# A change to a kernel

A Trainium2 kernel in raw Bass. Each change is traced through the code before it is run; then its result is given, and at the end why.

## The inputs

From the reference program:

~~~python
D_MODEL = 1024
BATCH = 1
SEQ = 512
DEPTH = 1
GRID_W = 64
F32 = jnp.float32
EPS = 1e-6
HY_WIDTH = D_MODEL // 4
NA_HEAD_DIM = 64
NA_WIDTH = D_MODEL // 2
NA_HEADS = NA_WIDTH // NA_HEAD_DIM
POOL_WIDTH = D_MODEL // 4
POOL_WINDOWS = (2, 4, 8, 16)
POOL_GROUPS = len(POOL_WINDOWS)
POOL_GROUP_DIM = POOL_WIDTH // POOL_GROUPS
IN_WIDTH = 3 * HY_WIDTH + 3 * NA_WIDTH + POOL_WIDTH
SHORT_CONV = 3
FILTER_EMB = 33
FILTER_BANDS = (FILTER_EMB - 1) // 2
FILTER_HIDDEN = 64
DECAY_FAST = 0.3
DECAY_SLOW = 1.5
DECAY_TARGET = 1e-2
NA_KH_MAX = 8
NA_KW = 16
N_EXPERTS = 16
EC_CAPACITY = 2
EXPERT_FF = 2 * D_MODEL
PLE_DIM = 256
GDN_HEADS = 4
GDN_DK = 128
GDN_DV = 128
CONV_WIDTH = 4
MLSTM_HEADS = 4
MLSTM_DQK = 64
MLSTM_DV = 128
CHUNK = 64
D_FF = -(-(8 * D_MODEL) // (3 * 256)) * 256
GDN_QK = GDN_HEADS * GDN_DK
GDN_V = GDN_HEADS * GDN_DV
ML_QK = MLSTM_HEADS * MLSTM_DQK
ML_V = MLSTM_HEADS * MLSTM_DV
CONV_CH = 2 * GDN_QK + GDN_V
NORM_EPS = 1e-6
def setup_inputs(seed=0):
    out = dict(first_inputs(seed))
    for name, value in second_inputs(seed + 1).items():
        if name != "x":
            out[name + "_2"] = value
    return out
def setup_inputs(seed=0):
    import zlib
    import numpy as np
    out = dict(_drawn_inputs(seed))
    spreads = {}
    factors = {'hy_short_b': 2.855,
     'hy_f_b1': 2.999,
     'hy_f_b2': 3.029,
     'hy_f_freq': 4.141,
     'na_rpb': 3.772,
     'mix_norm_g': 2.669,
     'norm2_g': 4.101,
     'gdn_norm_2': 4.219,
     'ml_i_bias_2': 200.0,
     'ml_norm_2': 3.859,
     'g_ple_2': 136.068,
     'g_ffn_2': 2.78}
    for name, (base, spread) in spreads.items():
        noise = np.random.default_rng([zlib.crc32(name.encode()), seed]).standard_normal(out[name].shape)
        drawn = base * np.exp(spread * noise) if base else spread * noise
        out[name] = __import__('jax').numpy.asarray(drawn.astype(out[name].dtype))
    for name, factor in factors.items():
        out[name] = (out[name] * factor).astype(out[name].dtype)
    return out
~~~

## The kernel

This version passes the check below. Parts that the changes do not touch are left out, as marked.

~~~python
from contextlib import ExitStack
import numpy as np
import concourse.bass as bass
from concourse import mybir
F32 = mybir.dt.float32
F32R = mybir.dt.float32r
ACT = mybir.ActivationFunctionType
ALU = mybir.AluOpType
AX = mybir.AxisListType
P = 128
D = 1024
L = 512
NT = L // P
KD = D // P
EPS = 1e-6
HY, NAW, PW = D // 4, D // 2, D // 4
NH, HD = 8, 64
# ... lines 18 to 22 left out
NKEY = KC * ROWS
# ... lines 24 to 31 left out
GH, DK = 4, 128
# ... lines 33 to 40 left out
R = 4
WCH = 2048
MSLOT = 4096
N_IN1, N_OUT1 = 10, 4
N_QKV, N_ASIDE, N_SG, N_BR = 12, 12, 16, 4
U_GATES = 4
U_MV = N_QKV + 1
# ... lines 48 to 60 left out
C_PG = C_PLE + N_PLE
# ... lines 62 to 83 left out
N_ROW = 656
SHARED = {
    "pe_tiles": (("proj_filled", 20), ("s_filled", 8), ("out1_filled", 8), ("w_filled", 4), ("vn_filled", 4), ("mb_filled", 4)),
    "pe_turns": (("pt_filled", 16), ("l2_filled", 8), ("gb_filled", 4), ("oa_filled", 4), ("ms_filled", 4), ("ple_filled", 8)),
    "pe_parts": (("pv_filled", 8), ("kk_filled", 4), ("sk_filled", 3), ("mo_filled", 4)),
    "dve_tiles": (("conv_done", 6), ("s_made", 8), ("out1_added", 8), ("cv_done", 12), ("l2_done", 8), ("vn_made", 4), ("br_used", 16), ("out2_added", 8), ("down_added", 8), ("pg_added", 8)),
    "dve_parts": (("proj_scaled", 6), ("neg_made", 8), ("xg_made", 4), ("prep_done", 4), ("ob_made", 16)),
    "act_tiles": (("proj_copied", 6), ("p_made", 32), ("qk_copied", 12), ("l2_sq", 8), ("w_made", 4), ("oa_made", 4), ("me_made", 4), ("oT_made", 8), ("pw_made", 8), ("pg_copied", 8)),
    "dve_variances": (("var1_made", 1), ("hvar_made", 2), ("nvar_made", 1), ("n2var_made", 1),
        ("ovar_made", 2)),
    "act_roots": (("sd1_made", 1), ("hsd_made", 2), ("nsd_made", 1), ("n2sd_made", 1), ("osd_made", 2)),
    "act_squares": (("xhi_made", 8), ("xsq_made", 4), ("psq_made", 2), ("nsq_made", 4), ("n2sq_made", 4), ("osq_made", 2), ("mixhi_made", 8)),
    "dve_squares": (("xlo_made", 8), ("hsq_made", 2), ("oTlo_made", 8), ("mixlo_made", 8)),
    "act_steps": (("decay_made", 4), ("fh_made", 2), ("va_copied", 7), ("z_copied", 4), ("pmix_copied", 2), ("rs_made", 8),
        ("ot_copied", 4), ("h2_first", 1), ("lg_exp", 1), ("h2_made", 3), ("gates_copied", 1), ("beta_made", 1), ("glog_made", 1), ("eg_made", 1),
# ... lines 99 to 113 left out
def program(nc, A, out):
    ctx = ExitStack()
    with ctx:
        arena_at = -(-nc.sbuf_base // 32) * 32
        arena = ctx.enter_context(nc.sbuf_tensor("arena", [P, 53200], F32))
        bank = [ctx.enter_context(nc.psum_tensor(f"bank{i}", [P, 512], F32)) for i in range(6)]
# ... lines 120 to 123 left out
        def S(name):
            sem = SHARED_AT[name][0] if name in SHARED_AT else name
            if sem not in named:
                named[sem] = ctx.enter_context(nc.semaphore(sem))
            return named[sem]
        def nth(name, n):
            return SHARED_AT[name][1] + n if name in SHARED_AT else n
# ... lines 131 to 138 left out
        def rounded(name, start, n):
            return nc.alloc_sbuf_tensor_at(name, [P, n], F32R, offset=arena_at + 4 * start)[:, :]
        x_res = view(0, NT, D)
        hT = view(4096, KD, L)
        ident = view(8192, P)
        ones = view(8320, P)
        utri = view(8448, P)
# ... lines 146 to 151 left out
        B = 11024 + WCH * R
# ... lines 153 to 202 left out
        bias = view(B + 27648, 3, NH * NKEY)
# ... lines 204 to 241 left out
        qkv = view(B + 4096, 12, L)
        gzT = view(B + 10240, 4, L)
        moT = view(B + 12288, 4, L)
# ... lines 245 to 247 left out
        GS = B + 19472
# ... lines 249 to 251 left out
        beta = view(GS + 256, NT, 4)
        gg = view(GS + 272, NT, 4)
        lf = view(GS + 288, NT, 4)
        ip = view(GS + 304, NT, 4)
        gc = view(GS + 320, NT, 4)
        eg = view(GS + 336, NT, 4)
        ebg = view(GS + 352, NT, 4)
# ... lines 259 to 263 left out
        T0 = B + 20480
        def tmp(i, n=1):
            return view(T0 + 512 * i, 512 * n)
# ... lines 267 to 273 left out
            def wait(self, n=None):
                self.eng.wait_ge(S(self.name), self.n if n is None else n)
# ... lines 276 to 296 left out
        blk = grow[:, 0:7 * P].rearrange("p (l c) -> p l c", c=P)
        maT = view(T0, 4, 512)
# ... lines 299 to 305 left out
        moff = [tmp(20), tmp(21)]
        xw = [tmp(22), tmp(23)]
        tin = view(0, 4, 512)
        tit = view(2048, 4, 512)
        wneg = view(B + 8192, 4, 512)
        vnew = [tmp(20), tmp(21)]
        state = tmp(22)
        egl = gsm[:, 0:16]
# ... lines 314 to 320 stand in the diff
        mvbank = [bank[5], bank[7], bank[0], bank[1]]
        l2bank = [bank[4], bank[6]]
        hhi = [rounded(f"input_rounded{k}", 4096 + 512 * k, L) for k in range(KD)]
        wlo = [rounded(f"weight_rest{i}", 11024 + WCH * i, WCH) for i in range(R)]
        def unit_chunk(j):
            return C_RING + (j - U_RING) // 2
        def unit_raw(j):
# ... lines 328 to 333 stand in the diff
        ahi = [rounded(f"hidden_rounded{k}", B + 512 * k if k < 8 else B + 13312 + 512 * k, L) for k in range(NFT)]
        fsilu = [view(B + 16384 + 512 * i, 512) for i in range(2)]
# ... lines 336 to 359 left out
        def norm_squares(act, norm, ready, step):
            for i in range(NT + 1):
# ... lines 362 to 367 left out
                if i:
                    act.wait_ge(S("norm_var"), NT * norm + i)
                    v = nstat[norm][:, i - 1:i]
                    act.activation(v, v, ACT.Sqrt).then_inc(S("norm_sd"), 1)
        def norm_var(dve, norm, i):
            dve.wait_ge(S("norm_sq"), NT * norm + i + 1)
            v = nstat[norm][:, i:i + 1]
            dve.tensor_scalar(v, v, 1.0 / D, EPS, ALU.mult, ALU.add).then_inc(S("norm_var"), 1)
# ... lines 376 to 391 left out
        def split_turn_act(act, norm, gain):
            for k in range(KD):
                act.wait_ge(S("norm_turned"), KD * (norm - N3) + k + 1)
                act.activation(hhi[k], bank[6 + k % 2][:, :], ACT.Copy, scale=col(gain, k)).then_inc(S("norm_ta"), 1)
        def split_turn_dve(dve, norm, gain):
            for k in range(KD):
                dve.wait_ge(S("norm_ta"), KD * (norm - N3) + k + 1)
                dve.scalar_tensor_tensor(out=hlo[k], in0=bank[6 + k % 2][:, :], scalar=col(gain, k),
                                         in1=hhi[k], op0=ALU.mult, op1=ALU.subtract).then_inc(S("norm_tv"), 1)
# ... lines 401 to 409 left out
        def second_pool(pool):
            pool.wait_ge(S("y_part"), NP * NFC)
            pool.memset(mv.rearrange("p i (h d) -> p (i h) d", d=129)[:, :, 128:129], 1.0).then_inc(S("mv_one"), 1)
# ... lines 413 to 433 stand in the diff
                    mm(b, wh[:, k, :], chlo[k], start=False, stop=False)
                    last = mm(b, wh[:, k, :], hhi[k], start=False, stop=k == KD - 1)
                if ks[-1] == KD - 1:
                    last.then_inc(S("unit_done"), 1)
# ... lines 438 to 450 stand in the diff
                for j in range(2):
                    pe.wait_ge(S("ulo_made"), j + 1)
                    wl = unit_lo(j).rearrange("p (k n) -> p k n", n=P)
                    for k in range(KD):
                        last = mm(bank[j][:, :], wl[:, k, :], hhi[k], start=False, stop=k == KD - 1)
                    last.then_inc(S("unit_done"), 1)
            def value_half(s, q):
# ... lines 458 to 464 stand in the diff
                    mm(b, chlo[k][:, t], wh, start=k == 0, stop=False)
                    mm(b, hhi[k][:, t], wl, start=False, stop=False)
                    last = mm(b, hhi[k][:, t], wh, start=False, stop=k == KD - 1)
                    if k == KD - 1 and i < NT - 1:
                        last.then_inc(S("mv_filled"), 1)
                if q == 1:
                    last.then_inc(S("unit_done"), 1)
            def aside(j):
                v, half = j // 2, j % 2
                if half == 0:
                    if v >= 2:
                        pe.wait_ge(S("aside_out"), v - 1)
                    elif v == 0:
                        pe.wait_ge(S("l2_sd"), 8)
# ... lines 479 to 484 stand in the diff
            for i in range(NT):
                last = mm(bank[7][:, P * i:P * i + P], r13[:, i:i + 1].to_broadcast([P, P]), ident, start=True, stop=True)
# ... lines 487 to 489 left out
            for u in range(4, N_QKV):
                pe.wait_ge(S("cv_done"), nth("cv_done", u - 3))
                unit_products(qkv_unit(u), bank[u % 4][:, :])
                if u == 4:
                    pe.wait_ge(S("gates_copied"), nth("gates_copied", 1))
# ... lines 495 to 521 stand in the diff
                    pe.wait_ge(S("mv_copied"), NT)
                for h in range(4):
                    mm(hv(bank[0], h), gg[:, n, h:h + 1].to_broadcast([P, P]), utri, start=True, stop=True)
# ... lines 525 to 527 left out
                for h in range(4):
                    mm(hv(bank[2], h), qkv[:, 4 + h, t], qkv[:, h, t], start=True, stop=True)
                for h in range(4):
                    last = mm(hv(bank[3], h), qkv[:, 4 + h, t], qkv[:, 4 + h, t], start=True, stop=True)
# ... lines 532 to 537 stand in the diff
                for j in range(3 if n < 3 else 1):
                    aside(2 + 3 * n + j)
            for n in range(4):
                pe.wait_ge(S("tt_made"), n + 1)
                if n == 0:
                    pe.wait_ge(S("prep_done"), nth("prep_done", 4))
                if n >= 2:
                    pe.wait_ge(S("t_made"), n - 1)
# ... lines 546 to 548 left out
            def x_of(u):
                n = u % 4
                pe.wait_ge(S("moff_made"), u + 1)
                pe.wait_ge(S("t_made"), u - 3)
# ... lines 553 to 556 left out
                last.then_inc(S("x_filled"), 1)
            x_of(4)
            for u in range(4, 28):
# ... lines 560 to 563 left out
                if u >= 6:
                    pe.wait_ge(S("tt_made"), u - 1)
# ... lines 566 to 570 left out
                if u < 24:
                    pe.wait_ge(S("tt_made"), u + 1)
                    pe.wait_ge(S("t_made"), u - 1)
# ... lines 574 to 581 left out
            for n in range(4):
                pe.wait_ge(S("tt_made"), 25 + n)
                if n == 0:
                    pe.wait_ge(S("aside_out"), N_ASIDE)
                if n:
                    pe.wait_ge(S("w_made"), nth("w_made", n))
# ... lines 588 to 590 left out
            pe.wait_ge(S("w_made"), nth("w_made", 4))
            pe.wait_ge(S("st_made"), 1)
            for n in range(4):
# ... lines 594 to 599 left out
                pe.wait_ge(S("vn_made"), nth("vn_made", n + 1))
                if n >= 2:
                    pe.wait_ge(S("oa_made"), nth("oa_made", n - 1))
# ... lines 603 to 611 left out
            pe.wait_ge(S("gg_made"), 4)
            pe.wait_ge(S("oa_made"), nth("oa_made", 4))
# ... lines 614 to 652 left out
            for br in range(2):
# ... lines 654 to 667 left out
                for f in range(8 * br, 8 * br + 8):
# ... lines 669 to 673 left out
                    wh = bhi[c % 2].rearrange("p (k n) -> p k n", n=512)
# ... lines 675 to 683 left out
            for j in range(4):
                n, kk = divmod(j, 2)
                pe.wait_ge(S("blo_made"), nth("blo_made", 4 + j + 1))
                wh = bhi[j % 2].rearrange("p (k n) -> p k n", n=512)
# ... lines 688 to 702 left out
            pe.wait_ge(S("out2_added"), nth("out2_added", 8))
            norm_turn_pe(pe, turn, N4)
            def up_tile(c, parts, f2, done):
                for which in range(2):
                    pe.wait_ge(S("wlo_made"), parts + which)
                    wh = whi[(c + which) % R].rearrange("p (k n) -> p k n", n=256)
# ... lines 709 to 725 left out
            for n in range(2):
                for d in range(6):
# ... lines 728 to 732 left out
                    wh = whi[c % R].rearrange("p (k n) -> p k n", n=512)
# ... lines 734 to 745 left out
            pe.wait_ge(S("down_added"), nth("down_added", 4))
            wait_chunk(pe, C_PLE)
            w = slot(C_PLE).rearrange("p (k n) -> p k n", n=1024)
            for u in range(8):
                i, n = u // 2, u % 2
                if u >= 4:
                    pe.wait_ge(S("pw_made"), nth("pw_made", u - 3))
# ... lines 753 to 756 left out
            pe.wait_ge(S("pw_made"), nth("pw_made", 8))
            norm_turn_pe(pe, turn, N5)
            pe.wait_ge(S("down_added"), nth("down_added", 8))
            for i in range(NT):
                t = slice(P * i, P * i + P)
                for n in range(2):
                    u = 2 * i + n
                    if u >= 4:
                        pe.wait_ge(S("pg_copied"), nth("pg_copied", u - 3))
                    for k in range(KD):
# ... lines 767 to 769 left out
                        wh = whi[(C_PG + j) % R].rearrange("p (k n) -> p k n", n=512)
# ... lines 771 to 776 left out
        def second_dve(dve, own):
            stt = dve.scalar_tensor_tensor
            tt = dve.tensor_tensor
            ts = dve.tensor_scalar
# ... lines 781 to 787 stand in the diff
                    .then_inc(S("norm_tv"), 1)
            rest_unit(0)
            rest_unit(1)
            dve.wait_ge(S("gfirst_in"), 16)
# ... lines 792 to 797 stand in the diff
            own(ts(veps, r1b, EPS, None, ALU.mult))
            own.wait()
            dve.wait_ge(S("norm_sq"), NT)
            stt(out=r13, in0=s3, scalar=1.0 / D, in1=veps, op0=ALU.mult, op1=ALU.add).then_inc(S("norm_var"), NT)
# ... lines 802 to 820 stand in the diff
                            op0=ALU.mult, op1=ALU.add))
# ... lines 822 to 829 stand in the diff
                    g3 = bank[6][:, 0:64].rearrange("p (i g) -> p i g", g=16)
                    own(tt(out=gate, in0=g3, in1=r13.unsqueeze(2).to_broadcast([P, NT, 16]), op=ALU.mult))
# ... lines 832 to 836 left out
                    stt(out=gl_, in0=gx, scalar=-1.0, in1=gx, op0=ALU.mult, op1=ALU.max).then_inc(S("gabs_made"), 1)
                if u == 6:
# ... lines 839 to 841 left out
                    stt(out=gg, in0=gg, scalar=-1.0, in1=ea.unsqueeze(1).to_broadcast([P, NT, 4]), op0=ALU.mult,
                        op1=ALU.mult).then_inc(S("gg_made"), 1)
                    stt(out=lf, in0=gx[:, :, 4:8], scalar=0.0, in1=gl_[:, :, 4:8], op0=ALU.min, op1=ALU.subtract)\
# ... lines 845 to 863 stand in the diff
                ps = bank[6 + v % 2][:, :]
                dve.wait_ge(S("unit_done"), U_ASIDE + v + 1)
                if v < 2:
                    last = stt(out=mq[:, v, :], in0=ps, scalar=MQ ** -0.5, in1=rrow, op0=ALU.mult, op1=ALU.mult)
                elif v < 4:
                    last = tt(out=mk[:, v - 2, :], in0=ps, in1=rrow, op=ALU.mult)
                elif v < 8:
                    last = tt(out=gzT[:, v - 4, :], in0=ps, in1=rrow, op=ALU.mult)
                else:
                    last = tt(out=moT[:, v - 8, :], in0=ps, in1=rrow, op=ALU.mult)
                last.then_inc(S("aside_out"), 1)
                rest_unit(U_ASIDE + v + 2)
            def gate_scale(f):
                b = bank[(4 + f % 2) if f < 4 else (7, 2)[f % 2]]
                dve.wait_ge(S("unit_done"), U_SG + f + 1)
                tt(out=sg[f], in0=b[:, :], in1=rrow, op=ALU.mult).then_inc(S("sg_scaled"), 1)
                rest_unit(U_SG + f + 2)
            def h3(v):
                return v.rearrange("p (h c) -> p h c", c=P)
            def per_token(v, n):
# ... lines 884 to 889 stand in the diff
                dve.wait_ge(S("gb_filled"), nth("gb_filled", n + 1))
                own(tt(out=h3(dec), in0=h3(bank[0][:, :]), in1=per_token(gc, n), op=ALU.subtract))
                own(tt(out=edec[:, n, :], in0=h3(bank[0][:, :])[:, :, P - 1], in1=gc[:, n, :], op=ALU.subtract))
# ... lines 893 to 906 left out
                own(tt(out=h3(kbg[:, n, :]), in0=h3(bank[4][:, :]), in1=per_token(ebg, n), op=ALU.mult))
                own(tt(out=h3(kdc[:, n, :]), in0=h3(bank[4][:, :]), in1=per_token(edec, n), op=ALU.mult))
# ... lines 909 to 920 stand in the diff
                tt(out=tit[:, n, :], in0=tit[:, n, :], in1=bank[2 + n % 2][:, :], op=ALU.subtract).then_inc(S("tt_made"), 1)
                if u % 4 == 3:
                    aside_scale(6 + (u - 7) // 4)
            dve.wait_ge(S("w_filled"), nth("w_filled", 4))
            dve.memset(state, 0.0).then_inc(S("st_made"), 1)
            for n in range(4):
                dve.wait_ge(S("vn_filled"), nth("vn_filled", n + 1))
                dve.tensor_copy(vnew[n % 2], bank[7][:, :]).then_inc(S("vn_made"), 1)
# ... lines 929 to 937 left out
            def head_var(br):
# ... lines 939 to 943 left out
                ts(hs, hs, 1.0 / P, EPS, ALU.mult, ALU.add).then_inc(S("ovar_made"), 1)
# ... lines 945 to 956 left out
            def mix_tile(f):
# ... lines 958 to 961 left out
                if f < 8:
                    tt(out=m, in0=sg[f], in1=ps, op=ALU.mult).then_inc(S("br_used"), 1)
                else:
                    own(tt(out=sg[f], in0=sg[f], in1=ps, op=ALU.mult))
                    own.wait()
                    tt(out=m, in0=m, in1=sg[f], op=ALU.add).then_inc(S("br_used"), 1)
# ... lines 968 to 987 left out
            for h in range(MH):
# ... lines 989 to 997 left out
                dve.wait_ge(S("me_made"), nth("me_made", h + 1))
# ... lines 999 to 1074 left out
            for c in range(N_OUT2 // 2):
                for i in range(NT):
                    dve.wait_ge(S("out2_filled"), 4 * c + i + 1)
                    xs = x_res[:, i, 512 * c:512 * c + 512]
                    tt(out=xs, in0=xs, in1=outbank[c][i][:, :], op=ALU.add).then_inc(S("out2_added"), 1)
# ... lines 1080 to 1116 left out
            def add_down(n, i):
                xs = x_res[:, i, 512 * n:512 * n + 512]
                tt(out=xs, in0=xs, in1=bank[4 * (1 - n) + i][:, :], op=ALU.add).then_inc(S("down_added"), 1)
# ... lines 1120 to 1129 left out
            def gate_rests(j):
                dve.wait_ge(S("whi_made"), NFT + 12 + j + 1)
                s = (C_PG + j) % R
                tt(out=wlo[s], in0=slot(C_PG + j), in1=whi[s], op=ALU.subtract).then_inc(S("wlo_made"), 1)
# ... lines 1134 to 1144 left out
            dve.wait_ge(S("pw_made"), nth("pw_made", 8))
            dve.wait_ge(S("pT_in"), 32)
            for i in range(NT):
                for n in range(2):
                    u = 2 * i + n
                    dve.wait_ge(S("pg_copied"), nth("pg_copied", u + 1))
# ... lines 1151 to 1154 left out
                    tt(out=xs, in0=xs, in1=g, op=ALU.add).then_inc(S("pg_added"), 1)
# ... lines 1156 to 1159 left out
        def second_act(act, own):
            fn = act.activation
            def round_unit(j):
                if j >= N_UNITS:
                    return
                if j < U_RING:
                    act.wait_ge(S("first_units_in"), 16)
# ... lines 1167 to 1174 stand in the diff
            def first_square(i):
                act.wait_ge(S("sc_added"), 8 * (NP - 1) + 2 * i + 4)
# ... lines 1177 to 1182 left out
            act.wait_ge(S("gain_made"), 1)
            for k in range(KD):
# ... lines 1185 to 1190 stand in the diff
                    act.wait_ge(S("norm_sq"), i)
                fn(view(T0 + 11264, D), kept[i], ACT.Square, accum_out=stat[:, 316 + i:317 + i])\
                    .then_inc(S("norm_sq"), 1)
            act.wait_ge(S("norm_var"), NT)
            fn(r_both, r_both, ACT.Sqrt).then_inc(S("norm_sd"), NT)
            def keep_tile(i):
                act.wait_ge(S("r_made"), 1)
                fn(kept[i], kept[i], ACT.Copy, scale=r1b[:, i:i + 1]).then_inc(S("x_first"), 1)
# ... lines 1199 to 1219 stand in the diff
                    act.wait_ge(S("rows_in"), 48)
                    own(fn(ea, row("alog"), ACT.Exp))
# ... lines 1222 to 1247 stand in the diff
                act.wait_ge(*((S("mv_filled"), i + 1) if i < NT - 1 else (S("unit_done"), U_MV + 4)))
# ... lines 1249 to 1254 stand in the diff
                    act.wait_ge(S("prep_done"), nth("prep_done", n))
                act.wait_ge(S("dec_ready"), n + 1)
                fn(egb, bank[0][:, :], ACT.Exp).then_inc(S("dec_made"), 1)
                fn(dec, dec, ACT.Exp).then_inc(S("dec_made"), 1)
                fn(edec[:, n, :], edec[:, n, :], ACT.Exp).then_inc(S("dec_made"), 1)
                for v in ((0, 1), (2, 3), (4,), (5,))[n]:
                    round_unit(U_ASIDE + v + 2)
            for n in range(4):
                act.wait_ge(S("t_filled"), n + 1)
                fn(tin[:, n, :], bank[4 + n % 2][:, :], ACT.Copy).then_inc(S("t_made"), 1)
            def x_out(u):
                n = u % 4
                act.wait_ge(S("x_filled"), u - 3)
                if u >= 6:
                    act.wait_ge(S("tc_filled"), u - 5)
                fn(xw[n % 2], bank[n % 2][:, :], ACT.Copy).then_inc(S("x_made"), 1)
            x_out(4)
            for u in range(4, 28):
# ... lines 1273 to 1275 left out
                if u < 24:
                    act.wait_ge(S("t_filled"), u + 1)
                    fn(tin[:, n, :], bank[4 + n % 2][:, :], ACT.Copy).then_inc(S("t_made"), 1)
                if u % 4 == 2:
                    round_unit(U_ASIDE + 6 + (u - 6) // 4 + 2)
            def gate_out(f):
                round_unit(U_SG + f + 2)
                act.wait_ge(S("sg_scaled"), f + 1)
                fn(sg[f], sg[f], ACT.Sigmoid).then_inc(S("sg_made"), 1)
            for n in range(4):
                act.wait_ge(S("w_filled"), nth("w_filled", n + 1))
                fn(wneg[:, n, :], bank[6][:, :], ACT.Copy, scale=-1.0).then_inc(S("w_made"), 1)
# ... lines 1288 to 1298 stand in the diff
                if br:
                    act.wait_ge(S("ob_made"), nth("ob_made", 16))
                    act.wait_ge(S("ovar_made"), nth("ovar_made", 1))
                else:
                    act.wait_ge(S("oa_made"), nth("oa_made", 4))
                fn(view(B + 8192, 2048), (oa, ob)[br].rearrange("p i d -> p (i d)"), ACT.Square).then_inc(S("osq_made"), 1)
            def head_roots(br):
                act.wait_ge(S("ovar_made"), nth("ovar_made", br + 1))
                hs = hstat[:, 16 * br:16 * br + 16]
                fn(hs, hs, ACT.Sqrt).then_inc(S("osd_made"), 1)
            def turned_out(u):
                act.wait_ge(S("oT_gated"), u + 1)
                fn(oThi[u], (gzT, moT)[u // 4][:, u % 4, :], ACT.Copy).then_inc(S("oT_made"), 1)
            def round_branch(j):
                if j == 0:
                    act.wait_ge(S("unit_done"), U_SG + 15)
# ... lines 1315 to 1322 left out
                fn(bhi[j % 2], slot(c), ACT.Copy).then_inc(S("bhi_made"), 1)
            def round_mixed(k):
                act.wait_ge(S("br_used"), nth("br_used", 8 + k + 1))
                fn(mixhi[k], mixed[:, k, :], ACT.Copy).then_inc(S("mixhi_made"), 1)
            for h in range(MH):
                act.wait_ge(S("mx_made"), 4 * h + 4)
                fn(expo, expo, ACT.Exp, scale=-1.0).then_inc(S("me_made"), 1)
# ... lines 1330 to 1349 left out
            act.wait_ge(S("unit_done"), N_UNITS)
# ... lines 1351 to 1360 left out
            def round_weights(c, loads):
                for which in range(2):
                    act.wait_ge(S(f"chunk_in{(c + which) % R}"), loads * 16)
                    fn(whi[(c + which) % R], slot(c + which), ACT.Copy).then_inc(S("whi_made"), 1)
            def up_silu(f2, filled, made):
                act.wait_ge(S("up_filled"), filled)
                act.wait_ge(S("act_made"), made)
                fn(fsilu[f2], bank[f2][:, :], ACT.Silu).then_inc(S("fsilu_made"), 1)
# ... lines 1369 to 1376 left out
            def round_down(n, d):
                j = 6 * n + d
                if n == 0:
                    for k in range(4 * d, min(4 * d + 4, NFT)):
# ... lines 1381 to 1383 left out
                        fn(ahi[k], actT[:, k, :], ACT.Copy).then_inc(S("ahi_made"), 1)
# ... lines 1385 to 1578 left out
        def _(pe):
            mm = nc.tensor.matmul
            turn = nc.tensor.transpose
            def proj(u):
# ... lines 1583 to 1585 left out
                wh = phi[c % 2].rearrange("p (k n) -> p k n", n=256)
# ... lines 1587 to 1928 left out
        def _(dve):
            own = Own(dve, "dve_own")
            stt = dve.scalar_tensor_tensor
# ... lines 1932 to 2407 left out
def tables():
# ... lines 2409 to 2434 left out
    blk = np.zeros((P, 7, P), f)
# ... lines 2436 to 2438 left out
    return dict(blk=blk, cosm=cosm, sinm=sinm, consts=consts.astype(f), invc=inv.reshape(P, 2 * L), mask=mask, pos=pos,
                deltas=deltas, wk=wk, negt=-t[:, 0], iota=np.arange(CAP, dtype=f))
def lay_out(a):
# ... lines 2442 to 2455 left out
    qkv = chunks(np.concatenate([gq, gk, gv], 1), P)
# ... lines 2457 to 2537 left out
~~~

## The check

Each version is built for the chip and then run in the instruction-level simulator with its race detector on. The run must end, and the outputs must be finite and agree with the reference within bounds. A version can fail by a data race, a semaphore race, a deadlock, NaN or inf, wrong values, a read of memory that it has not written, or a refusal by the build. The simulator fills memory that was never written with NaN and refuses most reads of bytes that still belong to an earlier tile.

## Change 1, to the kernel above

~~~diff
--- before.py
+++ after.py
@@ -314,7 +314,8 @@
         hlo = [rounded(f"input_rest{k}", T0 + 512 * k, L) for k in range(KD)]
         chlo = [rounded(f"mix_rest{k}", B + 512 * k, L) for k in range(KD)]
         first_lo = rounded("first_rest_units", T0, WCH)
-        unit_hi = [rounded("unit_rounded0", T0 + 12288, WCH // 2), rounded("unit_rounded1", B + 15360, WCH // 2)]
+        unit_rounded = [rounded("unit_rounded0", T0 + 12288, WCH // 2), rounded("unit_rounded1", B + 15360, WCH // 2),
+                        rounded("unit_rounded2", T0 + 2048, WCH // 2), rounded("unit_rounded3", T0 + 3072, WCH // 2)]
         rrow = view(B + 19968, L)
         gT = view(T0 + 2048, L)
         kept = [view(T0 + 4096 + o, D) for o in (0, 1024, 2048, 5120)]
@@ -328,6 +329,9 @@
             return first_half(view(T0, WCH), j) if j < U_RING else first_half(slot(unit_chunk(j)), j % 2)
         def unit_lo(j):
             return first_half(first_lo, j) if j < U_RING else first_half(wlo[unit_chunk(j) % R], j % 2)
+        unit_after = {2: 6, 3: 7, 4: 8, 5: 9, 6: 10, 8: 11, 9: 12, 10: 13, 11: 14}
+        def unit_hi(j):
+            return unit_rounded[j if j < 4 else j % 2]
         def qkv_unit(u):
             return u if u < U_GATES else u + 1
         whi = [rounded(f"weight_rounded{i}", T0 + 4096 + WCH * i, WCH) for i in range(R)]
@@ -413,21 +417,23 @@
             pool.wait_ge(S("xg_made"), nth("xg_made", NT))
             pool.dma_start(blk, A["blk"]).then_inc(S("gfirst_in"), 16)
             pool.wait_ge(S("gfirst_in"), 32)
-            pool.wait_ge(S("prep_done"), nth("prep_done", 4))
-            for l in range(7):
-                for n in range(4):
-                    u = 4 * l + n
-                    if u >= 2:
-                        pool.wait_ge(S("x_filled" if u - 2 >= 4 else "t_made"), u - 2 - 3 if u - 2 >= 4 else u - 1)
-                    pool.tensor_tensor(out=moff[n % 2].rearrange("p (h c) -> p h c", c=P),
-                                       in0=maT[:, n, :].rearrange("p (h c) -> p h c", c=P),
-                                       in1=blk[:, l, :].unsqueeze(1).to_broadcast([P, 4, P]), op=ALU.mult)\
-                        .then_inc(S("moff_made"), 1)
+            def by_head(v):
+                return v.rearrange("p (h c) -> p h c", c=P)
+            def off_diagonal(out_, n, l):
+                pool.tensor_tensor(out=by_head(out_), in0=by_head(maT[:, n, :]), in1=blk[:, l, :].unsqueeze(1).to_broadcast([P, 4, P]),
+                                   op=ALU.mult).then_inc(S("moff_made"), 1)
+            for n in range(4):
+                pool.wait_ge(S("prep_done"), nth("prep_done", n + 1))
+                off_diagonal(tit[:, n, :], n, 0)
+            for u in range(4, 28):
+                if u >= 6:
+                    pool.wait_ge(S("x_filled"), u - 5)
+                off_diagonal(moff[u % 2], u % 4, u // 4)
         def second_pe(pe, mm, turn):
             def unit_products(j, b, ks=range(KD)):
                 if ks[0] == 0:
                     pe.wait_ge(S("ulo_made"), j + 1)
-                wh = unit_hi[j % 2].rearrange("p (k n) -> p k n", n=P)
+                wh = unit_hi(j).rearrange("p (k n) -> p k n", n=P)
                 wl = unit_lo(j).rearrange("p (k n) -> p k n", n=P)
                 for k in ks:
                     mm(b, wl[:, k, :], hhi[k], start=k == 0, stop=False)
@@ -438,13 +444,13 @@
             def first_pair():
                 for j in range(2):
                     pe.wait_ge(S("uhi_made"), j + 1)
-                    wh = unit_hi[j].rearrange("p (k n) -> p k n", n=P)
+                    wh = unit_hi(j).rearrange("p (k n) -> p k n", n=P)
                     pe.wait_ge(S("norm_tv"), j + 1)
                     for k in range(KD):
                         pe.wait_ge(S("norm_ta"), k + 1)
                         mm(bank[j][:, :], wh[:, k, :], hhi[k], start=k == 0, stop=False)
                 for j in range(2):
-                    wh = unit_hi[j].rearrange("p (k n) -> p k n", n=P)
+                    wh = unit_hi(j).rearrange("p (k n) -> p k n", n=P)
                     for k in range(KD):
                         pe.wait_ge(S("norm_tv"), k + 1)
                         mm(bank[j][:, :], wh[:, k, :], chlo[k], start=False, stop=False)
@@ -458,7 +464,9 @@
                 j, k = U_MV + s, 2 * s + q
                 if q == 0:
                     pe.wait_ge(S("ulo_made"), j + 1)
-                wh = unit_hi[j % 2].rearrange("p (k n) -> p k n", n=512)[:, q, :]
+                    if s == 0:
+                        pe.wait_ge(S("cv_done"), nth("cv_done", 10))
+                wh = unit_hi(j).rearrange("p (k n) -> p k n", n=512)[:, q, :]
                 wl = unit_lo(j).rearrange("p (k n) -> p k n", n=512)[:, q, :]
                 for i in range(NT):
                     b, t = mvbank[i][:, :], slice(P * i, P * i + P)
@@ -479,6 +487,14 @@
                     else:
                         pe.wait_ge(S("mv_copied"), 2)
                 unit_products(U_ASIDE + v, bank[6 + v % 2][:, :], range(4 * half, 4 * half + 4))
+            def l2_sum(t):
+                pe.wait_ge(S("l2_sq"), nth("l2_sq", t + 1))
+                if t >= 2:
+                    pe.wait_ge(S("l2_sd"), t - 1)
+                if t == 1:
+                    pe.wait_ge(S("gc_copied"), 1)
+                    pe.wait_ge(S("eg_made"), nth("eg_made", 1))
+                mm(l2bank[t % 2][:, :], ones, tmp(t % 2), start=True, stop=True).then_inc(S("l2_filled"), 1)
             first_pair()
             unit_products(2, bank[2][:, :])
             pe.wait_ge(S("r_made"), 1)
@@ -495,27 +511,26 @@
                     for i in range(NT):
                         last = turn(bank[6][:, 16 * i:16 * i + 16], gT[0:16, P * i:P * i + P], ident[0:16, 0:16])
                     last.then_inc(S("gates_filled"), 1)
-            pe.wait_ge(S("gg_made"), 2)
-            mm(bank[6][:, 64:80], utri, gg.rearrange("p n h -> p (n h)"), start=True, stop=True).then_inc(S("gc_filled"), 1)
-            for t in range(8):
-                pe.wait_ge(S("l2_sq"), nth("l2_sq", t + 1))
-                if t >= 2:
-                    pe.wait_ge(S("l2_sd"), t - 1)
-                if t == 1:
-                    pe.wait_ge(S("gc_copied"), 1)
-                    pe.wait_ge(S("eg_made"), nth("eg_made", 1))
-                    pe.wait_ge(S("cv_done"), nth("cv_done", 10))
-                mm(l2bank[t % 2][:, :], ones, tmp(t % 2), start=True, stop=True).then_inc(S("l2_filled"), 1)
-                if t:
-                    value_half((t - 1) // 2, (t - 1) % 2)
+                if u == 7:
+                    pe.wait_ge(S("gg_made"), 2)
+                    mm(bank[6][:, 64:80], utri, gg.rearrange("p n h -> p (n h)"), start=True, stop=True)\
+                        .then_inc(S("gc_filled"), 1)
+                if u >= 8:
+                    l2_sum(u - 8)
+            for t in range(4, 8):
+                l2_sum(t)
+                value_half(t - 4, 0)
+                if t < 7:
+                    value_half(t - 4, 1)
             value_half(3, 1)
             aside(0)
             aside(1)
             pe.wait_ge(S("l2_done"), nth("l2_done", 8))
-            pe.wait_ge(S("cv_silu"), 12)
             pe.wait_ge(S("beta_made"), nth("beta_made", 1))
             for n in range(4):
                 t = slice(P * n, P * n + P)
+                if n == 0:
+                    pe.wait_ge(S("cv_silu"), 8)
                 if n:
                     pe.wait_ge(S("prep_done"), nth("prep_done", n))
                 if n == 0:
@@ -532,6 +547,8 @@
                 last.then_inc(S("kk_filled"), 1)
                 for h in range(4):
                     turn(hv(bank[4], h), qkv[:, 4 + h, t], ident)
+                if n == 0:
+                    pe.wait_ge(S("cv_silu"), 12)
                 for h in range(4):
                     last = turn(hv(bank[5], h), qkv[:, 8 + h, t], ident)
                 last.then_inc(S("kv_turned"), 1)
@@ -781,7 +798,7 @@
             def rest_unit(j):
                 if j < N_UNITS:
                     dve.wait_ge(S("uhi_made"), j + 1)
-                    tt(out=unit_lo(j), in0=unit_raw(j), in1=unit_hi[j % 2], op=ALU.subtract).then_inc(S("ulo_made"), 1)
+                    tt(out=unit_lo(j), in0=unit_raw(j), in1=unit_hi(j), op=ALU.subtract).then_inc(S("ulo_made"), 1)
             for k in range(KD):
                 dve.wait_ge(S("norm_ta"), k + 1)
                 stt(out=chlo[k], in0=bank[k][:, :], scalar=gcol[:, k:k + 1], in1=hhi[k], op0=ALU.mult, op1=ALU.subtract)\
@@ -792,6 +809,7 @@
             for i in range(NT):
                 tt(out=kept[i], in0=x_res[:, i, :], in1=grow, op=ALU.mult).then_inc(S("xg_made"), 1)
             s1, s3 = stat[:, 312:316], stat[:, 316:320]
+            rest_unit(2)
             dve.wait_ge(S("first_sq"), NT)
             own(ts(r1b, s1, 1.0 / D, EPS, ALU.mult, ALU.add))
             own.wait()
@@ -802,19 +820,26 @@
             dve.wait_ge(S("norm_sd"), NT)
             dve.reciprocal(r_both, r_both).then_inc(S("r_made"), 1)
             dve.wait_ge(S("r_made"), 1)
-            rest_unit(2)
             rest_unit(3)
+            rest_unit(4)
+            rest_unit(5)
             dve.wait_ge(S("rrow_filled"), 1)
             own(dve.tensor_copy(rrow, bank[7][:, :]))
             own.wait()
             def rb(name):
                 return row(name).unsqueeze(1).to_broadcast([P, NT, 4])
+            def l2_scale(t):
+                dve.wait_ge(S("l2_sd"), t + 1)
+                own(dve.reciprocal(tmp(2 + t % 2), tmp(2 + t % 2)))
+                own.wait()
+                stt(out=qkv[:, t, :], in0=qkv[:, t, :], scalar=DK ** -0.5 if t < 4 else 1.0, in1=tmp(2 + t % 2),
+                    op0=ALU.mult, op1=ALU.mult).then_inc(S("l2_done"), 1)
             for u in range(N_QKV):
                 ps = bank[u % 4]
                 dve.wait_ge(S("unit_done"), qkv_unit(u) + 1)
                 tt(out=ps[:, :], in0=ps[:, :], in1=rrow, op=ALU.mult).then_inc(S("q_scaled"), 1)
-                if u >= 2:
-                    rest_unit(qkv_unit(u) + 2)
+                if u in unit_after:
+                    rest_unit(unit_after[u])
                 dve.wait_ge(S("qk_copied"), nth("qk_copied", u + 1))
                 for j in (1, 2):
                     own(stt(out=qkv[:, u, j:L], in0=ps[:, 0:L - j], scalar=col(f"cw{3 - j}", u), in1=qkv[:, u, j:L],
@@ -822,8 +847,6 @@
                     own.wait()
                 stt(out=qkv[:, u, 3:L], in0=ps[:, 0:L - 3], scalar=col("cw0", u), in1=qkv[:, u, 3:L],
                     op0=ALU.mult, op1=ALU.add).then_inc(S("cv_done"), 1)
-                if u == 3:
-                    rest_unit(U_GATES + 2)
                 if u == 4:
                     dve.wait_ge(S("gates_filled"), nth("gates_filled", 1))
                     dve.wait_ge(S("rows_in"), 48)
@@ -845,19 +868,18 @@
                         .then_inc(S("gg_made"), 1)
                     dve.wait_ge(S("gg_made"), 2)
                     dve.engine_nop().then_inc(S("gg_made"), 2)
-            dve.wait_ge(S("gc_filled"), nth("gc_filled", 1))
-            dve.wait_ge(S("eg_made"), nth("eg_made", 1))
-            dve.tensor_copy(gc.rearrange("p n h -> p (n h)"), bank[6][:, 64:80]).then_inc(S("gc_copied"), 1)
-            dve.wait_ge(S("beta_made"), nth("beta_made", 1))
-            own(tt(out=ebg, in0=eg, in1=beta, op=ALU.mult))
-            for t in range(8):
-                dve.wait_ge(S("l2_sd"), t + 1)
-                own(dve.reciprocal(tmp(2 + t % 2), tmp(2 + t % 2)))
-                own.wait()
-                stt(out=qkv[:, t, :], in0=qkv[:, t, :], scalar=DK ** -0.5 if t < 4 else 1.0, in1=tmp(2 + t % 2),
-                    op0=ALU.mult, op1=ALU.mult).then_inc(S("l2_done"), 1)
-                if t >= 2 and t % 2 == 0:
-                    rest_unit(U_MV + t // 2 - 1 + 2)
+                if u == 8:
+                    dve.wait_ge(S("gc_filled"), nth("gc_filled", 1))
+                    dve.wait_ge(S("eg_made"), nth("eg_made", 1))
+                    dve.tensor_copy(gc.rearrange("p n h -> p (n h)"), bank[6][:, 64:80]).then_inc(S("gc_copied"), 1)
+                    dve.wait_ge(S("beta_made"), nth("beta_made", 1))
+                    own(tt(out=ebg, in0=eg, in1=beta, op=ALU.mult))
+                if u >= 9:
+                    l2_scale(u - 9)
+            for t in range(3, 8):
+                l2_scale(t)
+                if t >= 5:
+                    rest_unit(U_MV + t - 5 + 2)
             rest_unit(U_MV + 3 + 2)
             dve.wait_ge(S("l2_done"), nth("l2_done", 8))
             def aside_scale(v):
@@ -884,6 +906,10 @@
                 return v[:, n, :].unsqueeze(2).to_broadcast([P, 4, P])
             def every_head(m):
                 return m.unsqueeze(1).to_broadcast([P, 4, P])
+            def first_level(n):
+                dve.wait_ge(S("moff_made"), n + 1)
+                tt(out=h3(tit[:, n, :]), in0=every_head(ident), in1=h3(tit[:, n, :]), op=ALU.subtract)\
+                    .then_inc(S("tt_made"), 1)
             dve.wait_ge(S("x_kept"), 16 * NT)
             for n in range(4):
                 t = slice(P * n, P * n + P)
@@ -909,12 +935,12 @@
                 own(tt(out=h3(vbt[:, n, :]), in0=h3(bank[5][:, :]), in1=per_token(beta, n), op=ALU.mult))
                 own.wait()
                 dve.engine_nop().then_inc(S("prep_done"), 1)
-                for v in ((0, 1), (2, 3), (4,), (5,))[n]:
+                if n:
+                    first_level(n - 1)
+                for v in ((0, 1), (2, 3), (4,), ())[n]:
                     aside_scale(v)
-            for n in range(4):
-                dve.wait_ge(S("moff_made"), n + 1)
-                tt(out=h3(tit[:, n, :]), in0=every_head(ident), in1=h3(moff[n % 2]), op=ALU.subtract)\
-                    .then_inc(S("tt_made"), 1)
+            first_level(3)
+            aside_scale(5)
             for u in range(4, 28):
                 n = u % 4
                 dve.wait_ge(S("tc_filled"), u - 3)
@@ -1167,8 +1193,9 @@
                 else:
                     c = unit_chunk(j)
                     act.wait_ge(S(f"chunk_in{c % R}"), 16 * (c // R + 1))
-                    act.wait_ge(S("unit_done"), j - 1)
-                fn(unit_hi[j % 2], unit_raw(j), ACT.Copy).then_inc(S("uhi_made"), 1)
+                    if j >= 4:
+                        act.wait_ge(S("unit_done"), j - 1 if j >= 6 else j - 3)
+                fn(unit_hi(j), unit_raw(j), ACT.Copy).then_inc(S("uhi_made"), 1)
             round_unit(0)
             round_unit(1)
             own(fn(stat[:, 344:345], ones[:, 0:1], ACT.Sqrt))
@@ -1185,6 +1212,8 @@
                 act.wait_ge(S("norm_turned"), k + 1)
                 fn(hhi[k], bank[k][:, :], ACT.Copy, scale=gcol[:, k:k + 1]).then_inc(S("norm_ta"), 1)
             first_square(NT - 1)
+            round_unit(2)
+            round_unit(3)
             for i in range(NT):
                 act.wait_ge(S("xg_made"), nth("xg_made", i + 1))
                 if i:
@@ -1199,21 +1228,40 @@
             def conv_silu(u):
                 act.wait_ge(S("cv_done"), nth("cv_done", u + 1))
                 fn(qkv[:, u, :], qkv[:, u, :], ACT.Silu).then_inc(S("cv_silu"), 1)
-            round_unit(2)
-            round_unit(3)
+            round_unit(4)
+            round_unit(5)
+            def l2_square(t):
+                if t >= 2:
+                    act.wait_ge(S("l2_filled"), nth("l2_filled", t - 1))
+                fn(tmp(t % 2), qkv[:, t, :], ACT.Square).then_inc(S("l2_sq"), 1)
+            def l2_root(t):
+                act.wait_ge(S("l2_filled"), nth("l2_filled", t + 1))
+                if t >= 2:
+                    act.wait_ge(S("l2_done"), nth("l2_done", t - 1))
+                fn(tmp(2 + t % 2), l2bank[t % 2][:, :], ACT.Sqrt, bias=EPS).then_inc(S("l2_sd"), 1)
+                if t + 2 < 8:
+                    l2_square(t + 2)
             for u in range(N_QKV):
-                if u >= 2:
-                    round_unit(qkv_unit(u) + 2)
+                if u in unit_after:
+                    round_unit(unit_after[u])
+                if u == 3:
+                    act.wait_ge(S("unit_done"), U_GATES + 1)
+                    fn(gT, bank[5][:, :], ACT.Copy).then_inc(S("gates_copied"), 1)
                 act.wait_ge(S("q_scaled"), u + 1)
                 fn(qkv[:, u, :], bank[u % 4][:, :], ACT.Copy, scale=col("cw3", u)).then_inc(S("qk_copied"), 1)
-                if u >= 2:
+                if 2 <= u < 10:
                     conv_silu(u - 2)
                 if 1 <= u < 1 + NT:
                     keep_tile(u - 1)
-                if u == 3:
-                    act.wait_ge(S("unit_done"), U_GATES + 1)
-                    fn(gT, bank[5][:, :], ACT.Copy).then_inc(S("gates_copied"), 1)
-                    round_unit(U_GATES + 2)
+                if u == 7:
+                    act.wait_ge(S("gc_filled"), nth("gc_filled", 1))
+                    fn(eg.rearrange("p n h -> p (n h)"), bank[6][:, 64:80], ACT.Exp).then_inc(S("eg_made"), 1)
+                if u == 8:
+                    act.wait_ge(S("cv_silu"), 7)
+                    l2_square(0)
+                    l2_square(1)
+                if u >= 9:
+                    l2_root(u - 9)
                 if u == 5:
                     act.wait_ge(S("gabs_made"), nth("gabs_made", 1))
                     fn(beta, gate[:, :, 0:4], ACT.Sigmoid).then_inc(S("beta_made"), 1)
@@ -1222,26 +1270,10 @@
                     own(fn(gl_, gl_, ACT.Exp, scale=-1.0))
                     own.wait()
                     fn(gl_, gl_, ACT.Ln, bias=1.0).then_inc(S("glog_made"), 1)
-            act.wait_ge(S("gc_filled"), nth("gc_filled", 1))
-            fn(eg.rearrange("p n h -> p (n h)"), bank[6][:, 64:80], ACT.Exp).then_inc(S("eg_made"), 1)
-            conv_silu(10)
-            conv_silu(11)
-            act.wait_ge(S("cv_silu"), 12)
-            def l2_square(t):
-                if t >= 2:
-                    act.wait_ge(S("l2_filled"), nth("l2_filled", t - 1))
-                fn(tmp(t % 2), qkv[:, t, :], ACT.Square).then_inc(S("l2_sq"), 1)
-            l2_square(0)
-            l2_square(1)
-            for t in range(8):
-                act.wait_ge(S("l2_filled"), nth("l2_filled", t + 1))
-                if t >= 2:
-                    act.wait_ge(S("l2_done"), nth("l2_done", t - 1))
-                fn(tmp(2 + t % 2), l2bank[t % 2][:, :], ACT.Sqrt, bias=EPS).then_inc(S("l2_sd"), 1)
-                if t + 2 < 8:
-                    l2_square(t + 2)
-                if t >= 2 and t % 2 == 0:
-                    round_unit(U_MV + t // 2 - 1 + 2)
+            for t in range(3, 8):
+                l2_root(t)
+                if t >= 5:
+                    round_unit(U_MV + t - 5 + 2)
             round_unit(U_MV + 3 + 2)
             act.wait_ge(S("mv_one"), 1)
             for i in range(NT):
@@ -1249,6 +1281,8 @@
                 fn(mv[:, i, :].rearrange("p (h d) -> p h d", d=129)[:, :, 0:128],
                    mvbank[i][:, :].rearrange("p (h d) -> p h d", d=P), ACT.Copy, scale=r13[:, i:i + 1])\
                     .then_inc(S("mv_copied"), 1)
+            for u in range(8, N_QKV):
+                conv_silu(u)
             for n in range(4):
                 act.wait_ge(S("gb_filled"), nth("gb_filled", n + 1))
                 if n:
@@ -1288,11 +1322,13 @@
             for n in range(4):
                 act.wait_ge(S("oa_filled"), nth("oa_filled", n + 1))
                 fn(oa[:, n, :], bank[n % 2][:, :], ACT.Copy).then_inc(S("oa_made"), 1)
+                if n == 0:
+                    act.wait_ge(S("aside_out"), N_ASIDE)
+                    fn(gzT, gzT, ACT.Silu).then_inc(S("head_gates1"), 1)
                 gate_out(n)
-            act.wait_ge(S("aside_out"), N_ASIDE)
-            fn(moT, moT, ACT.Sigmoid).then_inc(S("head_gates2"), 1)
+                if n == 1:
+                    fn(moT, moT, ACT.Sigmoid).then_inc(S("head_gates2"), 1)
             gate_out(4)
-            fn(gzT, gzT, ACT.Silu).then_inc(S("head_gates1"), 1)
             act.wait_ge(S("mcol_filled"), nth("mcol_filled", 1))
             fn(emcol.rearrange("p i h -> p (i h)"), bank[2][:, 16:32], ACT.Exp, scale=-1.0).then_inc(S("em_made"), 1)
             def head_squares(br):
~~~

### Trace

1. The hunks, in the diff's order.
- `unit_hi` becomes four buffers. New ones are T0+2048..3072 and T0+3072..4096; `gT` is T0+2048..2560.
- `unit_after` is a map from u to the unit prepared; `unit_hi(j)` picks buffer j for j < 4, else j % 2.
- Pool: level 0 is written into `tit[:, n]` after `prep_done` n+1; levels 1 to 6 stay in `moff`.
- `first_pair`, `unit_products`, `value_half` use `unit_hi(j)`; the `cv_done` 10 wait moves into `value_half`.
- PE: `l2_sum` is introduced; `gc_filled` moves to u == 7, `l2_sum(u - 8)` to u >= 8, four sums remain after the loop.
- PE: `cv_silu` 12 splits into 8 and 12.
- DVE: `rest_unit` calls move; `l2_scale(u - 9)` joins the loop at u >= 9; the gc copy moves to u == 8.
- DVE: `first_level` works in place on `tit` inside the prep loop; `aside_scale(5)` moves.
- ACT: the `unit_done` wait becomes none for j < 4, j-3 for 4 and 5, j-1 from 6.
- ACT: `eg` at u == 7, `l2_square(0)` and `(1)` at u == 8, `l2_root(u - 9)` at u >= 9, `conv_silu(8..11)` after the mv copies.
- ACT: the head gates (`gzT` Silu, `moT` Sigmoid) move into the `oa` loop.

2. Buffers of the early units. Does `gT` land on live data in `unit_rounded2`? `gT` is written by ACT after `act.wait_ge(S("unit_done"), U_GATES + 1)`, that is 5, so units 0 to 4 are finished. The DVE read of `unit_hi(2)` came before `ulo_made` 3, on which unit 2's products waited. That closes it. Units 4 and 5 reuse buffers 0 and 1 after `unit_done` 1 and 2; unit 6 waits 5, so unit 4 is done. Earlier owners of T0+2048..4096 stand in lines left out.

3. Do the `unit_after` trips stall? At u = 5 ACT rounds unit 9 after `unit_done` 8, unit 7, which PE issues at u = 6 after `cv_done` 3. At u = 6 unit 10 waits `unit_done` 9, unit 8, issued at u = 7 ahead of the `gg_made` wait. At u = 8 unit 11 waits `unit_done` 10, unit 9, issued by PE at u = 8 ahead of `l2_sum(0)`. None of these stalls.

4. Level 0 in `tit`. Pool waits `prep_done` n+1 and DVE calls `first_level(n - 1)` after incrementing `prep_done` to n+1, so the `moff_made` n it waits for depends only on an earlier `prep_done`. The region is the old x_res, released by `dve.wait_ge(S("x_kept"), 16 * NT)`. For u = 4 and 5 `moff` has no earlier reader now. u = 6 waits `x_filled` 1, which is x_of(4), the reader of moff[0]. This part holds.

5. Shared semaphores. `nth` adds a fixed offset, `SHARED_AT[name][1] + n`, so names of one group must be incremented one after the other. The computing lines are left out, but the tuples carry counts, and the before version kept this order. The groups whose members now interleave are to be checked:
- "act_steps": gates at u = 3, beta and glog at u = 5 or so, eg at u = 7. The listed order survives.
- "dve_tiles": `("cv_done", 12), ("l2_done", 8)`. Now `l2_scale(0)` comes at u = 9, before cv 10 and 11.
- "act_tiles": `("qk_copied", 12), ("l2_sq", 8)`. Now `l2_square(0)` and `(1)` come at u = 8, before qk_copied 10, 11 and 12.

6. "dve_tiles" first. Relative to the `cv_done` offset the DVE sequence is cv0..cv9 = 10, l2_0 = 11, cv10 = 12, l2_1 = 13, cv11 = 14, l2_2 = 15. ACT's `l2_root(2)` waits `l2_done` 1, value 13: it gets l2_1, later than needed but reachable. t = 4 waits 15, exactly l2_2. `conv_silu(10)` waits value 11, which l2_0 meets early, yet `l2_root(7)` ahead of it on ACT waits value 18, past cv11. On its own this group would survive.

7. "act_tiles" next, with numbers. Offsets: proj_copied 6 and p_made 32 give 38 for `qk_copied`; 38 + 12 = 50 for `l2_sq`. ACT at u = 8 has made nine qk copies, value 47, then `l2_square(0)` and `l2_square(1)` bring 49.

PE at u = 8 issues unit 9's products, then `l2_sum(0)`, which does `pe.wait_ge(S("l2_sq"), nth("l2_sq", t + 1))`, that is 50 + 1 = 51. Can ACT raise 49 to 51?

8. ACT at u = 9: `round_unit(12)` waits `unit_done` 11, which is unit 10. PE issues unit 10 only at its u = 9, after `l2_sum(0)` in program order. So ACT stops there, and even past it `act.wait_ge(S("q_scaled"), u + 1)` needs DVE at u = 9, which waits `unit_done` of `qkv_unit(9) + 1` = 11.

DVE finishes u = 8 (rest of unit 11, `gc_copied`, `ebg`) and stops on that same `unit_done` 11. PE holds at 51, ACT at `unit_done` 11, DVE at `unit_done` 11. No other printed line increments the group before the `w_made` step. The cycle is closed.

9. Could some slack break it? Were qk copy 9 to happen, the value would be 50, still below 51; the next increment is `l2_square(2)` in `l2_root(0)`, after `l2_filled` 1, which PE's blocked `l2_sum(0)` gives. So the count is short by either route.

A related fault lies behind it: DVE's `qk_copied` wait at u = 9 is value 48, already met by `l2_square(0)`, so the stt on `qkv[:, 9, ...]` would race with ACT's copy. It is never reached, since DVE halts before scaling u = 9.

10. Remaining places, briefly. `l2_filled` in "pe_turns" comes before `gb_filled` still. `tmp(0..3)` of the l2 steps lies at T0..T0+2048, over `first_lo`, whose units 0 and 1 are long finished. The head gates wait `aside_out` 12 before `gzT` and `moT` change. The `cv_silu` split gives q and k at 8, v at 12, matching the PE reads of `qkv[:, 8 + h, t]`.

11. Weighing. The hang rests on printed constants and on the fixed order of three engine streams, so it comes on every schedule. The race on `qkv[:, 9]` sits behind it and cannot be met first. The one reservation is the unseen computation of `SHARED_AT`, which `nth` and the listed counts nearly determine. The forecast is a deadlock, with PE waiting for the `l2_sq` count in `l2_sum(0)`.

Verdict before the run: it deadlocks (chance of passing: 4 in 100).

### Result

The version deadlocked.

~~~text
DeadlockException: Deadlock detected!
simulate(): machine quiescent with 39 timeline(s) still parked — deadlock:
  core 0 I-3259: parked on SemWait { wait: SyncWait { sync_type: semaphore, id: 166, ant_name: Some("act_tiles"), wait_mode: sem_ge_imm, wait_value: Some(51), wait_reg: None }, receive_overhead_ns: 29 }
  core 0 I-508: parked on SemWait { wait: SyncWait { sync_type: semaphore, id: 128, ant_name: Some("unit_done"), wait_mode: sem_ge_imm, wait_value: Some(12), wait_reg: None }, receive_overhead_ns: 0 }
  core 0 I-7351: parked on SemWait { wait: SyncWait { sync_type: semaphore, id: 128, ant_name: Some("unit_done"), wait_mode: sem_ge_imm, wait_value: Some(11), wait_reg: None }, receive_overhead_ns: 7 }
[cut]
~~~

## Trying a fix

Steps 7 and 8 found it: "act_tiles" parked at 51 is `l2_sum(0)`; "unit_done" 11 fits DVE at u = 9. The message is cut. `l2_sq` and, per step 6, `l2_done` need groups whose order still holds; "act_squares" and "dve_squares" likely offer one without new semaphores.

~~~diff
--- before.py
+++ after.py
@@ -87,12 +87,12 @@
     "pe_turns": (("pt_filled", 16), ("l2_filled", 8), ("gb_filled", 4), ("oa_filled", 4), ("ms_filled", 4), ("ple_filled", 8)),
     "pe_parts": (("pv_filled", 8), ("kk_filled", 4), ("sk_filled", 3), ("mo_filled", 4)),
-    "dve_tiles": (("conv_done", 6), ("s_made", 8), ("out1_added", 8), ("cv_done", 12), ("l2_done", 8), ("vn_made", 4), ("br_used", 16), ("out2_added", 8), ("down_added", 8), ("pg_added", 8)),
+    "dve_tiles": (("conv_done", 6), ("s_made", 8), ("out1_added", 8), ("cv_done", 12), ("vn_made", 4), ("br_used", 16), ("out2_added", 8), ("down_added", 8), ("pg_added", 8)),
     "dve_parts": (("proj_scaled", 6), ("neg_made", 8), ("xg_made", 4), ("prep_done", 4), ("ob_made", 16)),
-    "act_tiles": (("proj_copied", 6), ("p_made", 32), ("qk_copied", 12), ("l2_sq", 8), ("w_made", 4), ("oa_made", 4), ("me_made", 4), ("oT_made", 8), ("pw_made", 8), ("pg_copied", 8)),
+    "act_tiles": (("proj_copied", 6), ("p_made", 32), ("qk_copied", 12), ("w_made", 4), ("oa_made", 4), ("me_made", 4), ("oT_made", 8), ("pw_made", 8), ("pg_copied", 8)),
     "dve_variances": (("var1_made", 1), ("hvar_made", 2), ("nvar_made", 1), ("n2var_made", 1),
         ("ovar_made", 2)),
     "act_roots": (("sd1_made", 1), ("hsd_made", 2), ("nsd_made", 1), ("n2sd_made", 1), ("osd_made", 2)),
-    "act_squares": (("xhi_made", 8), ("xsq_made", 4), ("psq_made", 2), ("nsq_made", 4), ("n2sq_made", 4), ("osq_made", 2), ("mixhi_made", 8)),
-    "dve_squares": (("xlo_made", 8), ("hsq_made", 2), ("oTlo_made", 8), ("mixlo_made", 8)),
+    "act_squares": (("xhi_made", 8), ("xsq_made", 4), ("psq_made", 2), ("nsq_made", 4), ("n2sq_made", 4), ("l2_sq", 8), ("osq_made", 2), ("mixhi_made", 8)),
+    "dve_squares": (("xlo_made", 8), ("hsq_made", 2), ("l2_done", 8), ("oTlo_made", 8), ("mixlo_made", 8)),
     "act_steps": (("decay_made", 4), ("fh_made", 2), ("va_copied", 7), ("z_copied", 4), ("pmix_copied", 2), ("rs_made", 8),
         ("ot_copied", 4), ("h2_first", 1), ("lg_exp", 1), ("h2_made", 3), ("gates_copied", 1), ("beta_made", 1), ("glog_made", 1), ("eg_made", 1),
~~~

`l2_sum(0)` now waits for the first `l2_sq` after 22 earlier squares, which `l2_square(0)` gives, and `qk_copied` 10 again means the tenth copy. Traced onward, units 10 to 18 and sums 1 to 7 find their counts. The risks are the unseen computation of `SHARED_AT`, the places of `n2sq_made` and `hsq_made` in left-out lines, and earlier data under the new buffers at T0+2048, which the deadlock may have hidden. Chance of passing: 77 in 100.

The patched version passed the check.

The run bears out the patch as a cure: in their new groups `l2_sq` and `l2_done` start after the earlier names are complete. It gives up no overlap or part of the change and adds no semaphore. The places after `n2sq_made` and `hsq_made` were guessed at left-out lines, and the pass supports them. The `l2_done` move was not tested alone, and step 6 did not call for it, as the try says: it judged that group survivable. The patched version was not run on a chip.

## Why change 1 failed

The rule comes from the code: `return SHARED_AT[name][1] + n` gives each name in a group a fixed offset. An offset wait for the nth increment of a name passes exactly there only if the earlier names have by then made all their increments and no later name has begun. A wait met elsewhere can still be safe, as step 6 shows, where the increment it needs has come by then and the one it waits for does not depend on it. Before the change, the squares followed all twelve copies and `l2_scale` followed the convolution loop. A chip would hang as well, since the counts and the program order are the kernel's own (not run).

The trace in hindsight. The forecast was right, and steps 7 and 8 decided it. The message settles the reservation in step 11 about the left-out `SHARED_AT` computation for this group. Step 2 left earlier owners of T0+2048..4096 open; the deadlock does not settle that, though the patched version keeps those buffers and passes.

Step 9's second fault is sound but was not reached. The patched version lacks it, because the copies alone raise that part of the count there. Step 6's early meeting of the `cv_done` 11 wait by `l2_scale(0)` is gone there too.

To carry over. When work is moved so that two names sharing one counted semaphore interleave, write out the increments in each engine's program order and compare every offset wait with the count reached. Check both for a wait that falls short and for one met too early by the other name.
